# A change to a kernel

A Trainium2 kernel in Tile. Each change is traced through the code before it is run; then its result is given, and at the end why.

## The inputs

From the reference program:

~~~python
D_MODEL = 1024
BATCH = 1
SEQ = 1024
DEPTH = 2
N_MIXERS = 2
CONV_WIDTH = 31
POOL_WINDOWS = (2, 4, 8, 16)
N_POOL_GROUPS = len(POOL_WINDOWS)
POOL_GROUP_DIM = D_MODEL // N_POOL_GROUPS
D_FF = ((8 * D_MODEL // 3 + 255) // 256) * 256
N_ADA = 6
EPS = 1e-6
N_CONV_LAYERS = (DEPTH + 1) // 2
N_POOL_LAYERS = DEPTH // 2
kernel_name = "hybrid_conformer_conv_multiscale_pool_trunk"
_drawn_inputs = setup_inputs
def setup_inputs(seed: int = 0) -> dict:
    key = jax.random.key(seed)
    ks = iter(jax.random.split(key, 32))
    D, F = D_MODEL, D_FF
    nrm = lambda shape, s: jax.random.normal(next(ks), shape, jnp.float32) * s
    return {
        "x": nrm((BATCH, SEQ, D), 1.0),
        "c": nrm((BATCH, D), 1.0),
        "ada_w": nrm((DEPTH, D, N_ADA * D), 0.5 * D ** -0.5),
        "ada_b": nrm((DEPTH, N_ADA * D), 0.01),
        "norm_mix_g": 1.0 + nrm((DEPTH, D), 0.02),
        "norm_ffn_g": 1.0 + nrm((DEPTH, D), 0.02),
        "conv_w1": nrm((N_CONV_LAYERS, D, 2 * D), D ** -0.5),
        "conv_b1": nrm((N_CONV_LAYERS, 2 * D), 0.01),
        "conv_wdw": nrm((N_CONV_LAYERS, CONV_WIDTH, D), CONV_WIDTH ** -0.5),
        "conv_bdw": nrm((N_CONV_LAYERS, D), 0.01),
        "conv_ln_g": 1.0 + nrm((N_CONV_LAYERS, D), 0.02),
        "conv_ln_b": nrm((N_CONV_LAYERS, D), 0.01),
        "conv_w2": nrm((N_CONV_LAYERS, D, D), D ** -0.5),
        "conv_b2": nrm((N_CONV_LAYERS, D), 0.01),
        "pool_w": nrm((N_POOL_LAYERS, N_POOL_GROUPS, POOL_GROUP_DIM, POOL_GROUP_DIM), POOL_GROUP_DIM ** -0.5),
        "pool_ls": 1.0 + nrm((N_POOL_LAYERS, D), 0.02),
        "ffn_w_gate": nrm((DEPTH, D, F), D ** -0.5),
        "ffn_w_up": nrm((DEPTH, D, F), D ** -0.5),
        "ffn_w_down": nrm((DEPTH, F, D), F ** -0.5),
        "final_g": 1.0 + nrm((D,), 0.02),
    }
def setup_inputs(seed=0):
    import zlib
    import numpy as np
    out = dict(_drawn_inputs(seed))
    spreads = {}
    factors = {'ada_b': 2.817,
     'norm_mix_g': 3.078,
     'norm_ffn_g': 2.879,
     'conv_b1': 8.0,
     'conv_bdw': 5.308,
     'conv_ln_g': 3.871,
     'conv_ln_b': 8.0,
     'conv_b2': 5.964,
     'pool_ls': 4.758,
     'final_g': 2.836}
    for name, (base, spread) in spreads.items():
        noise = np.random.default_rng([zlib.crc32(name.encode()), seed]).standard_normal(out[name].shape)
        drawn = base * np.exp(spread * noise) if base else spread * noise
        out[name] = __import__('jax').numpy.asarray(drawn.astype(out[name].dtype))
    for name, factor in factors.items():
        out[name] = (out[name] * factor).astype(out[name].dtype)
    return out
~~~

## The kernel

This version passes the check below. Parts that the changes do not touch are left out, as marked.

~~~python
import math
from contextlib import ExitStack, contextmanager
import concourse.bass as bass
import concourse.tile as tile
from concourse import mybir
from concourse.masks import make_identity
from concourse._compat import with_exitstack
F32 = mybir.dt.float32
F32R = mybir.dt.float32r
I32 = mybir.dt.int32
AF = mybir.ActivationFunctionType
ALU = mybir.AluOpType
MUL, ADD, SUB = ALU.mult, ALU.add, ALU.subtract
P = 128
D = 1024
S = 1024
KT = D // P
F = 2816
NF = F // P
DEPTH = 2
CW = 31
HALO = CW - 1
WINDOWS = (2, 4, 8, 16)
PHALO = max(WINDOWS) - 1
ALIGN = 32
EPS = 1e-6
CHUNKS = ((0, 512), (512, 512))
CENTRED = (0, 2, 3, 1, 5, 6, 4, 7)
ENDS = ((0, 256), (256, 256))
GROUP = 2
W_BUFS = 9
RAW_BUFS = 4
ADA_BUFS = 2
BANKS = 6
FIRST = 4
SHARED = (5, 6)
PHASED = (7,)
PH = 4
SHIFTS = 8
# ... lines 40 to 51 stand in the diff
PREPARED = 120
PLAIN, UNTIL = 4, 18
WHOLE = 8
GATE_SLOTS = (6, 9, 12, 14, 17, 19, 22, 24)
T2_AT, T3_AT = ((0, 1), (0, 1), (1, 0), (0, 1)), ((1, 0), (1, 0), (0, 1), (1, 0))
TURNED = ((27,), (22, 25, 26, 29))
UP_SLOTS = (3, 6, 9, 11, 14, 17, 20, 23)
OUT_AT = 5
DELAY = {"stats": 2.75, "spread": 1.5}
DELAY_FIRST = {"stats": 2.75, "spread": 2.6}
DELAY_AMONG = {"stats": 2.75, "spread": 4.2}
DELAY_BEHIND = {"stats": 8, "spread": 4}
_COLS = {}
_n = 0
for _name, _w in (
    ("ada_b", DEPTH * 6 * KT), ("norm_mix_g", DEPTH * KT), ("norm_ffn_g", DEPTH * KT),
    ("conv_b1", 2 * KT), ("conv_bdw", KT), ("conv_ln_g", KT), ("conv_ln_b", KT), ("conv_b2", KT),
    ("c", KT), ("pool_ls", KT), ("final_g", KT), ("conv_wdw", CW * KT),
):
    _COLS[_name] = _n
    _n += _w
NVEC = _n
class Chunk:
    def __init__(self, i):
        self.i = i
        self.t0, self.n = CHUNKS[i]
        self.width = HALO + self.n
        self.made = 0
PRICES = {
    "V": {"": (0.07, 0.00104, 0.06)},
    "G": {"": (0.15, 0.0021, 0.06), "tensor_scalar": (0.2, 0.0009, 0.06), "memset": (0.06, 0.0, 0.0), "tensor_copy": (0.2, 0.0, 0.0)},
    "S": {"": (0.1, 0.00083, 0.09)},
}
class Engine:
    def __init__(self, eng, key, clock, prices, order):
        self.eng, self.key, self.clock, self.prices, self.order = eng, key, clock, prices, order
        self.spent = 0.0
    def price(self, name, n, scalars=0):
        fixed, each, scalar = self.prices.get(name, self.prices[""])
        return fixed + n * each + scalars * scalar
    def __getattr__(self, name):
        def issue(out, *args, **kw):
            n = math.prod(out.shape[1:])
            scalars = sum(1 for a in (*args, *kw.values()) if n > 1 and hasattr(a, "shape") and a.shape[-1] == 1)
            cost = self.price(name, n, scalars)
            self.clock[self.key] = max(self.clock[self.key], self.clock["PE"]) + cost
            self.spent += cost
            self.last = self.order(getattr(self.eng, name)(out, *args, **kw))
            return self.last
        return issue
@with_exitstack
def trunk(ctx, tc, xT, c, vec, ada, adan, w1, w2, wgu, wdn, wpl, wph, out):
    nc = tc.nc
    ctx.enter_context(tc.manual_schedule(engines={mybir.EngineType.PE}))
    clock = {"PE": 0.0, "V": 0.0, "G": 0.0, "S": 0.0}
    V_ = Engine(nc.vector, "V", clock, PRICES["V"], lambda i: order(i))
    G_ = Engine(nc.gpsimd, "G", clock, PRICES["G"], lambda i: order(i))
    S_ = Engine(nc.scalar, "S", clock, PRICES["S"], lambda i: order(i))
    engines = {"V": V_, "G": G_, "S": S_}
    last_mm, fixed = [None], [0.0025]
    synced = mybir.DependencyInfo(mybir.DependencyClass.Sync, mybir.DependencyReason.DATA)
    behind = [False]
    edge = mybir.DependencyInfo(mybir.DependencyClass.NoSync, mybir.DependencyReason.DATA)
    def matmul(out, lhsT, rhs, start, stop, **kw):
        n = out.shape[-1]
        clock["PE"] += n / 2400 * (1 if rhs.dtype == F32R else 4) + fixed[0]
        last_mm[0] = nc.tensor.matmul(out, lhsT, rhs, start=start, stop=stop, **kw).ins.name
    def order(ins):
        if behind[0] and last_mm[0] is not None:
            tc.add_manual_dep(ins.ins, last_mm[0], edge, reason="behind the products")
        return ins
    class Dma:
        def dma_start(self, *a):
            return order(nc.sync.dma_start(*a))
    sync = Dma()
    last_load = [None]
    def load_next(dst, src):
        d = nc.sync.dma_start(dst, src)
        if last_load[0] is not None:
            tc.add_manual_dep(d.ins, last_load[0], edge, reason="loads in order")
# ... lines 132 to 137 left out
    slots = ctx.enter_context(tc.tile_pool(name="slots", bufs=2 * KT))
    wts = ctx.enter_context(tc.tile_pool(name="wts", bufs=W_BUFS))
    raws = ctx.enter_context(tc.tile_pool(name="raws", bufs=RAW_BUFS))
    tmp = ctx.enter_context(tc.tile_pool(name="tmp", bufs=2))
    ps = ctx.enter_context(tc.tile_pool(name="ps", bufs=BANKS, space=bass.MemoryType.PSUM))
# ... lines 143 to 154 left out
        before = {k: engines[k].spent for k in "VG"}
# ... lines 156 to 181 left out
    class Task:
# ... lines 183 to 186 left out
        def step(self, e):
            if e != "V" or self.done or clock["PE"] < self.until and not forced[0]:
                return False
            try:
                if self.mark is None:
                    self.mark = clock["PE"] - V_.spent
                said = next(self.gen)
                if said == "wait":
                    return False
                if said in LOAD:
                    self.until = clock["PE"] + LOAD[said]
                    if said == "mean":
# ... lines 199 to 208 left out
    def slot(ch, name, dt=F32R):
        return slots.tile([P, ch.n], dt, tag=f"s{ch.i}", name=nm(name))
# ... lines 211 to 218 left out
    def bank(name):
        return ps.tile([P, 512], F32, tag="mm", name=nm(name))
    def spare_bank(name):
        return ps.tile([P, 512], F32, tag="ca", name=nm(name), bufs=2)
    alt = [0]
    def output(name, spread):
        if spread:
            alt[0] += 1
            if alt[0] % 4 == 0:
                return spare_bank(name)
        return bank(name)
# ... lines 230 to 236 left out
        return raws.tile([P, D], dt, tag="wide", name=nm(name), bufs=1)
# ... lines 238 to 242 left out
    crow = raws.tile([P, D], F32, tag="raw", name="crow")[0:1]
# ... lines 244 to 271 left out
        w = raws.tile([P, D], F32, tag="ada", name=nm("adaw"), bufs=ADA_BUFS)
        sync.dma_start(w, src)
        return w
    def ada_task(l, js):
        def gen():
            todo = [(j, k) for j in js for k in range(KT)]
            ws = [ada_load(ada[(l * 6 + j) * KT + k]) for j, k in todo[:ADA_BUFS]]
            for i, (j, k) in enumerate(todo):
                yield "next" if lax[0] else "slow"
# ... lines 281 to 302 left out
            eng.tensor_tensor(dst, dst, V(g, lk, n), op=MUL)
        elif j in (2, 5):
            dst = (gate_m if j == 2 else gate_f)[:, lk : lk + n]
            eng.tensor_scalar(dst, m, 1.0, None, op0=ADD)
            if j == 2 and l % 2 == 1:
                eng.tensor_tensor(dst, dst, V("pool_ls", k, n), op=MUL)
    Q = D // 4
    def ada_columns(js):
        todo = [(j, k) for j in js for k in range(KT)]
        src = lambda j, k: adan[k, :, (j - 2) * D : (j - 1) * D]
        ws = [ada_load(src(*t)) for t in todo[:ADA_BUFS]]
        rows, done = None, iter(())
        for i, (j, k) in enumerate(todo):
            if i % ADA_BUFS == 0:
                yield "late" if i == 0 else "second" if i == ADA_BUFS else "load"
                next(done, None)
                if k == 0:
                    acc = bank("ada")
                if rows is not None:
                    done, rows = columns_done(j - 1, rows, acc[:, Q : Q + KT]), None
                    next(done)
            w = ws.pop(0)
            for g in range(4):
                matmul(acc[32 * g : 32 * g + 32, :Q], ccols[:, k, :], w[:, g * Q : g * Q + Q], start=k == 0, stop=k == KT - 1)
            clock["PE"] -= 1.3
            if i % ADA_BUFS == ADA_BUFS - 1:
                ws += [ada_load(src(*t)) for t in todo[i + 1 : i + 1 + ADA_BUFS]]
            if k == KT - 1:
                rows = tmp.tile([P, Q], F32, tag="rows", name=nm("rows"), bufs=1)
                S_.copy(rows, acc[:, :Q])
                if hold[0] is not None:
                    tc.add_manual_dep(S_.last.ins, st["silu"], edge, reason="behind the gate")
        held_back.append((j, rows))
    held_back = []
    def columns_done(j, rows, cols):
        for h in range(2):
            matmul(cols[:, 4 * h : 4 * h + 4], rows[:, h * P : h * P + P], quarters, start=True, stop=True)
        yield
        m = mod[:, j * KT : (j + 1) * KT]
        V_.tensor_tensor(m.rearrange("p (q h) -> p q h", h=2), cols[:, :KT].rearrange("p (h q) -> p q h", h=2),
                         V("ada_b", j * KT, KT).rearrange("p (q h) -> p q h", h=2), op=ADD)
        ada_gains(0, j, 0, KT, G_)
        ada_done.add((0, j))
    def shift(l, j, k):
        b = (l * 6 + j) * KT + k
        return mod[:, b : b + 1]
    copies, hold = [], [None]
    scaled_taps = []
    def copied(ins):
        copies.append(ins)
        if hold[0] is not None:
            tc.add_manual_dep(ins, hold[0], edge, reason="behind the squares")
    def load_weight(src, n=D, load=nc.sync.dma_start, summed=False, low=None):
        raw = raws.tile([P, D], F32, tag="raw", name=nm("raw"))[:, :n]
        as_src = lambda t: t if len(src.shape) == 2 else t.rearrange("p (a b) -> p a b", a=src.shape[1])
        load(as_src(raw), src)
        hi, lo = (wts.tile([P, D], F32R, tag="w", name=nm("w"))[:, :n] for _ in range(2))
        S_.copy(hi, raw)
        copied(S_.last.ins)
        if summed:
            S_.activation(lo, raw, AF.Copy, scale=-1.0)
            copied(S_.last.ins)
            order(nc.gpsimd.dma_start(as_src(lo), src, accum_op=ADD))
            clock["G"] = max(clock["G"], clock["PE"]) + 1.0
            return hi, lo
        (low or either(n)).tensor_tensor(lo, raw, hi.bitcast(F32), op=SUB)
        return hi, lo
    def products(out, wt, k, act, first, last, o=0, n=None):
        wk = slice(k * P, (k + 1) * P)
        for i, (wp, a) in enumerate(((0, 0), (0, 1), (1, 0))):
            cols = act[a][:, o : o + n] if n else act[a]
            matmul(out, wt[wp][:, wk], cols, start=first and i == 0, stop=last and i == 2)
    def rsqrt(v, y, t):
        V_.tensor_scalar(y.bitcast(I32), v.bitcast(I32), 1, None, op0=ALU.logical_shift_right)
        V_.tensor_scalar(y.bitcast(I32), y.bitcast(I32), -1, 0x5F3759DF, op0=MUL, op1=ADD)
        yield
        for _ in range(3):
            V_.tensor_tensor(t, v, y, op=MUL)
            yield
            V_.scalar_tensor_tensor(t, t, -0.5, y, op0=MUL, op1=MUL)
# ... lines 383 to 391 stand in the diff
        count = n // P
        yield "stats"
        b = bank("var")
        parts = (acc, *more)
        cover[0]()
        for j, part in enumerate(parts):
            for i in range(count):
                matmul(b[:, i : i + 1], part[:, i * P : (i + 1) * P], ones[:, 0:1], start=not more or i + j == 0,
                       stop=part is parts[-1], **({"skip_group_check": True} if more else {}))
        warm(warmed)
        cover[1]()
        v, t = b[:, :count], b[:, 16 : 16 + count]
        V_.tensor_scalar(v, v, EPS, None, op0=ADD)
        col = tmp.tile([P, 16], F32, tag=tag, name=nm("col"), bufs=1)[:, :count]
        yield from rsqrt(v, col, t)
        yield "spread"
        r = spare_bank("rstd") if "taps_done" in st else bank("rstd")
        for i in range(count):
            matmul(r[:, i * P : (i + 1) * P], col[:, i : i + 1].broadcast_to([P, P]), ident, start=True, stop=True)
        warm(0 if more else warmed)
        cover[2]()
        r = r[:, :n]
        if not keep:
            return r
        held = temp(n, "ny", 2)
        S_.copy(held, r)
        return held
    class Squares:
        def __init__(self, ch, psum=False):
            self.ch, self.acc, self.psum = ch, None, psum
        def add(self, k):
            ch = self.ch
            if self.acc is None:
                self.acc = bank("acc") if self.psum else temp(ch.n, "acc", 2)
                S_.activation(self.acc, x[ch.i][k], AF.Square)
            else:
                sq = temp(ch.n)
                S_.activation(sq, x[ch.i][k], AF.Square)
                was = self.acc
                if self.psum and k == KT - 1:
                    self.acc = temp(ch.n, "acc", 2)
                V_.tensor_tensor(self.acc, was, sq, op=ADD)
    def sum_sq(srcs, n, into=None):
        acc = None
        for s in srcs:
            if acc is None:
                acc = temp(n, "acc", 2) if into is None else into[:, :n]
                S_.activation(acc, s, AF.Square)
            else:
                sq = temp(n)
                S_.activation(sq, s, AF.Square)
                V_.tensor_tensor(acc, acc, sq, op=ADD)
            yield
        return acc
    def xsub(ch, k, o, n):
        return x[ch.i][k][:, o : o + n]
    def rms(ch, keep=False):
        acc = yield from sum_sq(x[ch.i], ch.n)
        return (yield from mean_rsqrt(acc, ch.n, keep))
    def now(gen):
        while True:
            try:
                next(gen)
            except StopIteration as e:
                return e.value
    def modulated(ch, l, ffn, h, rstd, k, lows=None):
        lk = l * KT + k
        t = temp(ch.n)
        sc = (scale_f if ffn else scale_m)[:, lk : lk + 1]
        sh = shift(l, 3 if ffn else 0, k)
        V_.scalar_tensor_tensor(t, x[ch.i][k], sc, rstd, op0=MUL, op1=MUL)
        if lows and k > 1:
            tc.add_manual_dep(V_.last.ins, lows[k - 2], edge, reason="in the products' order")
        hi, lo = h[k]
        S_.activation(hi, t, AF.Identity, bias=sh)
        V_.scalar_tensor_tensor(lo, t, sh, hi.bitcast(F32), op0=ADD, op1=SUB)
        if lows is not None:
            lows.append(V_.last.ins.name)
    def norm(ch, l, ffn, key, keep=False, squares=None, **kw):
        h = [(slot(ch, "hhi"), slot(ch, "hlo")) for _ in range(KT)]
# ... lines 472 to 490 left out
    def run_units(cap, early):
# ... lines 492 to 495 left out
        def ahead():
            held = sum(cost(w) for w in loaded) + used[0] + reserve[0]
            while queue and (held + cost(queue[0]) <= cap or not loaded or isinstance(queue[0], Pair) and all(
# ... lines 499 to 503 left out
                else:
                    loaded.append(w.load() if isinstance(w, Pair) else load_weight(w, summed=True))
# ... lines 506 to 538 left out
    def conv_in(*todo, later=False):
        def emit(take):
            got = {}
            for each in todo:
# ... lines 543 to 551 left out
                b = [bank("a"), bank("g")]
# ... lines 553 to 565 left out
        tiles = list(dict.fromkeys(e[1] for e in todo if isinstance(e, tuple)))
        unit(emit, *[w1[p, i] for p in tiles for i in range(2)])
    def conv_split(ch, p, early):
        def emit(take):
            conv_u(ch, p)
            a, g = spare_bank("a"), spare_bank("g")
# ... lines 572 to 577 left out
            def part(ks):
                for k in ks:
                    products(g, wt, k, st["h", ch.i][k], k == 0, k == KT - 1)
            part(range(early))
            st["split"] = part
# ... lines 583 to 585 left out
    class Taps:
        def __init__(self, ch, p):
            self.ch, self.p, self.done, self.urgent = ch, p, False, False
            self.next, self.acc, self.part, self.busy = 0, None, None, 0
            tasks.append(self)
        def step(self, e):
# ... lines 592 to 597 left out
            if self.next < CW - 1:
                if e == "V" and self.acc is None and sum(isinstance(t, Taps) and t.acc is not None for t in tasks) >= 2:
                    return False
                if e == "G":
                    if self.acc is None and self.part is None and sum(isinstance(t, Taps) and t.part is not None for t in tasks) >= 2:
                        return False
                    if self.next >= CW - 3:
                        return False
                j = self.next
                self.next += 1
                if e == "V":
                    src = u[:, j : j + n]
                    if self.acc is None:
                        self.acc = spare_bank("ca")
# ... lines 612 to 619 left out
                elif self.part is None:
                    self.part = window(n, "pa")
                    G_.tensor_scalar(self.part, u[:, j : j + n], w(j), 0.0, op0=MUL, op1=ADD)
                    if st.get("behind norm"):
                        tc.add_manual_dep(G_.last.ins, st.pop("behind norm"), synced, reason="behind the norm")
                else:
# ... lines 626 to 628 left out
                    G_.tensor_tensor(self.part, self.part, pr, op=ADD)
# ... lines 630 to 632 left out
            if self.part is not None:
                V_.tensor_tensor(self.acc, self.part, self.acc, op=ADD)
# ... lines 635 to 641 left out
    class Phased:
        def __init__(self, i):
            self.i, self.p = i, PHASED[i]
        def load(self):
# ... lines 646 to 651 left out
        def forward(self):
            u = st["u", 0, self.p][:, : PH * PHLEN].rearrange("p (s q) -> p q s", q=PH)
            self.u = []
            for h in range(2):
                b = bank("ph")
# ... lines 657 to 664 left out
        def conv(self):
            b = bank("pc")
# ... lines 667 to 672 left out
        def back(self):
            b = bank("pz")
# ... lines 675 to 688 left out
    def centred(vs, mean, n):
        held = temp(n, "ny", 2)
        S_.copy(held, mean)
        for k in range(KT):
            if k % 3 == 1:
                G_.tensor_tensor(vs[k], vs[k], held, op=SUB)
            else:
                V_.tensor_tensor(vs[k], vs[k], mean, op=SUB)
# ... lines 697 to 726 left out
    def layer_norm_silu(ch):
# ... lines 728 to 735 left out
        yield "stats" if ch.i else "mean"
        b = bank("mean")
# ... lines 738 to 761 left out
    def conv_out(ch, squares, behind=None):
# ... lines 763 to 768 left out
        def emit_of(ds):
            def emit(take):
                del copies[:]
                wts = [take() for _ in ds]
                bs = [bank("y") for _ in ds]
# ... lines 774 to 813 left out
        bufs = [window(end, "win") for _ in range(2 if w > 2 else 1)]
# ... lines 815 to 849 left out
    def ffn_p1(ch, l, f, pick, soon=False, home=None, first=0):
        def emit(take):
# ... lines 852 to 859 left out
            with tc.high_priority(offset=first):
                gated(ch, f, outs, soon, home=home)
        return emit, (wgu[l, f, 0], wgu[l, f, 1])
    def gated(ch, f, outs, soon=False, held=None, home=None):
        if home is None:
            hi, lo = st["g", ch.i, f] = gslots(ch)
        elif home == "wide":
# ... lines 867 to 869 left out
            g = raws.tile([P, D], F32R, tag="ada", name=nm("gpair"), bufs=ADA_BUFS)
            st.setdefault("G", []).append(g)
            hi, lo = st["g", ch.i, f] = g[:, FRONT], g[:, BACK]
        t = temp(ch.n) if held is None and home is None else temp(ch.n, "ny", 2)
# ... lines 874 to 965 left out
    class Pair:
        def __init__(self, ch, l, f, which):
            self.ch, self.l, self.f, self.which, self.made = ch, l, f, which, None
        def load(self):
            self.raws, self.srcs = [], []
            for i in range(2):
                raw = raws.tile([P, D], F32, tag="raw", name=nm("raw"))
# ... lines 973 to 1017 left out
        S_.activation(lo, raw, AF.Copy, scale=-1.0)
# ... lines 1019 to 1025 left out
    class Downs:
# ... lines 1027 to 1032 left out
                self.raw = raws.tile([P, D], F32, tag="raw", name=nm("raw")).rearrange("p (f d) -> p f d", f=2)
                src = wdn[self.l, self.fs[0] : self.fs[0] + 2].rearrange("f p d -> p f d")[:, :, self.dps[0] * 2 * P : (self.dps[1] + 1) * 2 * P]
                nc.sync.dma_start(self.raw, src)
        def load(self, dp):
# ... lines 1037 to 1051 left out
        def slot(self, out=None):
            d = self.todo.pop(0)
            self.load(d // 2)
# ... lines 1055 to 1061 left out
            if d % 2 == 0:
                self.load(d // 2 + 1)
            pace()
    def ffn_pair(ch, l, me, following, downs, later, plain_first=False):
        def emit(take):
# ... lines 1067 to 1080 left out
            if downs is not None:
                downs.load(downs.dps[0])
            if later is not None:
                later.fetch()
            a, e = bank(name), bank(name)
# ... lines 1086 to 1116 left out
            if later is not None:
                later.load(later.dps[0])
# ... lines 1119 to 1140 left out
    def alone(downs, later=None):
        def emit(take):
            if later is not None:
                later.fetch()
            while downs.todo:
                downs.slot(lambda n: output(n, True))
                if later is not None and len(downs.todo) == 4:
                    later.load(later.dps[0])
            reserve[0] = 0
        return emit, ()
    def ffn_mixed(ch, l, plain, until, at_end=False, beside=None):
        soon = plain == 2
        before = []
# ... lines 1154 to 1159 left out
        for i, f in enumerate(range(plain - 2, until - 2, 2)):
            first, second = Downs(ch, l, (f, f + 1), (0, 1)), Downs(ch, l, (f, f + 1), (2, 3))
            for at, d in ((2 * i + 1, first), (2 * i + 2, second)):
# ... lines 1163 to 1175 left out
        paired.append((lambda take: last.load(last.dps[1]), ()))
# ... lines 1177 to 1220 left out
    class JointDowns(Downs):
# ... lines 1222 to 1224 left out
        def slot(self, out=None):
            d, ch = self.todo.pop(0)
            self.load(d // 2)
            wt = self.tiles[d // 2]
            b = (out or spare_bank)("dn")
# ... lines 1230 to 1234 left out
            if d % 2 == 0:
                self.load(d // 2 + 1)
# ... lines 1237 to 1286 left out
    def streamed(name, home):
        got = []
        for k in range(KT // 2):
            tiles = [slot(home, name) for _ in range(2)]
# ... lines 1291 to 1294 left out
    def joint_unit(l, me, following, downs, later, first=False, last=False):
        def emit(take):
# ... lines 1297 to 1305 left out
            a, left, right = bank(name), bank(name), bank(name)
# ... lines 1307 to 1311 left out
            def block(out, part, acts, start):
                for k, act in enumerate(acts):
                    cols = slice(k * P, (k + 1) * P)
                    for i, (wp, x_) in enumerate(((0, 0), (0, 1), (1, 0))):
                        matmul(out, w[part][wp][:, cols], act[x_], start=start and k + i == 0, stop=k == half - 1 and i == 2,
# ... lines 1317 to 1352 left out
            if later is not None:
                later.load(later.dps[0])
# ... lines 1355 to 1370 left out
            else:
# ... lines 1372 to 1379 left out
                for t, home, (ch, f) in zip((ra, qa, rb, qb), st["G"], ((A, 0), (A, 1), (B, 0), (B, 1))):
                    hi, lo = home[:, FRONT], home[:, BACK]
# ... lines 1382 to 1386 left out
    def ffn_joint(l, start):
# ... lines 1388 to 1394 left out
        def begin(take):
            mates[0].front()
            for each in mine[0]:
                for dp in each.dps:
                    each.load(dp)
# ... lines 1400 to 1404 left out
        (second,), (final,) = mine[-2:]
        return us, [alone(second, final), alone(final)]
    def ending(ch, l, fs):
# ... lines 1408 to 1431 left out
        def emit(take):
# ... lines 1433 to 1435 left out
            for s, (o, n) in enumerate(ENDS):
# ... lines 1437 to 1439 left out
                for d in range(KT):
                    if d % 2 == 0:
                        banks = {q: bank("dn") for q in (d, d + 1)}
# ... lines 1443 to 1455 left out
                    if d == 3 or d >= 6:
                        next(behind_it, None)
# ... lines 1458 to 1461 left out
                next(behind_it)
# ... lines 1463 to 1473 left out
    spread_c = [bank("c") for _ in range(2)]
# ... lines 1475 to 1507 left out
    warm(WARM[0])
    b = bank("var")
    count = A.n // P
    for i in range(count):
# ... lines 1512 to 1514 left out
    at = behind_that(summed, "while the tensor engine sums")
    gain_of(0)
    v, t = b[:, :count], b[:, 16 : 16 + count]
    V_.tensor_scalar(v, v, EPS, None, op0=ADD)
    at = behind_that(at, "in order")
    col = tmp.tile([P, 16], F32, tag="col1", name=nm("col"), bufs=1)[:, :count]
    now(rsqrt(v, col, t))
    rooted = V_.last.ins.name
    warm(WARM[1])
    r = bank("rstd")
    for i in range(count):
        matmul(r[:, i * P : (i + 1) * P], col[:, i : i + 1].broadcast_to([P, P]), ident, start=True, stop=True)
    warm(WARM[2])
    rstd_a = temp(A.n, "ny", 2)
    h_a = st["h", 0] = [(slot(A, "hhi"), slot(A, "hlo")) for _ in range(KT)]
    fb = [bank("first") for _ in range(BANKS)] + [spare_bank("first") for _ in range(2 * FIRST - BANKS)]
    for k in range(KT + 1):
# ... lines 1532 to 1535 left out
        if k > 0:
            dot = V_.last.ins.name
            if k > 1:
                V_.scalar_tensor_tensor(h_a[k - 1][1], t, mod[:, k - 1 : k], h_a[k - 1][0].bitcast(F32), op0=ADD, op1=SUB)
                if k < KT:
                    behind_that(dot, "the scalar engine's part takes that long")
# ... lines 1542 to 1544 left out
        if k < KT:
# ... lines 1546 to 1560 left out
            else:
                first_hi = S_.last.ins.name
                raw = raws.tile([P, D], F32, tag="raw", name=nm("raw"))
# ... lines 1564 to 1566 left out
                S_.copy(rstd_a, r)
                tc.add_manual_dep(S_.last.ins, first_hi, edge, reason="the first tile reads the bank")
                V_.tensor_tensor(wt[1], raw, wt[0].bitcast(F32), op=SUB)
                at = behind_that(t_last, "in order")
                V_.scalar_tensor_tensor(h_a[0][1], t, mod[:, 0:1], h_a[0][0].bitcast(F32), op0=ADD, op1=SUB)
                lo_last = behind_that(at, "in order")
    for e in clock:
        clock[e] = max(clock.values())
    fixed[0] = 0.0135
    early = []
    for i in range(2):
        early.append(load_weight(w1[FIRST, i], load=load_next))
        for k in range(EARLY_X + i, KT, 2):
            load_next(x[1][k], xT[:, k, B.t0 : B.t0 + B.n])
    acc_b = temp(B.n, "acc", 2)
    for k in range(KT):
        sq = window(B.n, "sq") if k else acc_b
        S_.activation(sq, x[1][k], AF.Square)
        if k:
            (G_ if k < EARLY_X else V_).tensor_tensor(acc_b, acc_b, sq, op=ADD)
    for p in range(FIRST):
        conv_u(A, p)
        conv_glu(A, p, fb[2 * p], fb[2 * p + 1])
    st["taps", 0], st["taps", 1] = [False] * KT, [False] * KT
    T = {}
    def put(name, gen, urgent=False, **kw):
        def emit(take):
            T[name] = Task(gen(), urgent, **kw)
        unit(emit)
    def need(*names):
        unit(lambda take: finish(*(T[n] for n in names)))
    def taps(ch, *ps):
        def emit(take):
            for p in ps:
                T["taps", ch.i, p] = Taps(ch, p)
        unit(emit)
    def ada_need(*names):
        def emit(take):
            while not all(n in ada_done for n in names):
                forced[0] = True
                t = T["ada", names[0][0]]
                e = "V"
                if not step(t, e):
                    raise RuntimeError("nothing moves")
            forced[0] = False
        unit(emit)
    def ada_first(take):
        T["ada", 0] = Task(ada_columns((2, 3, 4)), False, 0)
        T["ada", 0].free = True
    unit(ada_first)
    def norm_first():
        squares = Squares(B)
        squares.acc = acc_b
        yield "settle"
        yield from norm(B, 0, False, ("h", 1), squares=squares)
    unit(lambda take: T.__setitem__("norm_b", Task(norm_first(), True, delay=DELAY_FIRST)))
    taps(A, *range(FIRST))
    for p in range(FIRST, SHARED[0]):
        conv_in((A, p))
    ph = Phased(0)
    conv_in(*[(A, p) for p in SHARED], None, *[(B, p) for p in SHARED])
    conv_in((A, KT - 1), ph.load, (B, KT - 1), ph.forward)
    put("ln_a", lambda: layer_norm_silu(A), True)
    rest = list(range(SHARED[0]))
    for p in rest[:-1]:
        conv_in((B, p), later=p == rest[-2])
        if p < 2:
            unit(lambda take, piece=(ph.conv, ph.back)[p]: piece())
    unit(lambda take: finish(*(T["taps", 0, p] for p in range(KT) if p not in PHASED)))
    conv_split(B, rest[-1], EARLY_K)
    unit(lambda take: finish(T["ada", 0]))
    need("ln_a")
    unit(lambda take: [conv_glu(*each) for each in st.pop("glus")])
    sq_a = Squares(A)
    gates = ada_columns((5,))
    def spread_held(take):
        now(columns_done(*held_back.pop(), bank("adac")))
    gates_on = lambda *a: next(gates, None)
    conv_out(A, sq_a, {2: spread_held, 3: gates_on, 5: gates_on})
    def norm_split(take):
# ... lines 1647 to 1653 stand in the diff
    unit(lambda take: st.__setitem__("hi", S_.last.ins.name))
    unit(lambda take: (hold.__setitem__(0, None), stretch.__setitem__(0, STRETCH), fixed.__setitem__(0, 0.0025), reserve.__setitem__(0, 0)))
    unit(lambda take: conv_glu(*st.pop("behind"), st.pop("hi")))
    unit(lambda take: st.__setitem__("behind norm", V_.last.ins.name))
    taps(B, *range(KT))
    put("ln_b", lambda: layer_norm_silu(B))
    fa = ffn(A, 0, False)
    fa[:GROUP + 1] = [ffn_first(A, 0, gates_on), own(fa[GROUP])]
    for i, (e, ws) in enumerate(fa):
        if i == len(fa) - OUT_B:
            need("ln_b")
            sq_b = Squares(B)
            conv_out(B, sq_b)
            unit(lambda take: T.__setitem__("norm_bf", Task(norm(B, 0, True, ("h", 1), squares=sq_b), True)))
        if i == GROUP:
            unit(spread_held)
            unit(lambda take: T.__setitem__(("ada", 1), ada_task(1, range(6))))
        unit(e, *ws)
        if i == 0:
            unit(lambda take: (gates_on(), hold.__setitem__(0, st["silu"])))
        if i == 1:
            unit(lambda take: hold.__setitem__(0, None))
    need("norm_bf")
    unit(lambda take: stretch.__setitem__(0, 1.0))
    def pool_stats(ch, into=None):
        acc = yield from sum_sq(x[ch.i], ch.n, into)
        steps = st["spread", ch.i] = mean_rsqrt(acc, ch.n, True, "col2")
        for said in steps:
            if said == "spread":
                break
            yield said
    def pool(ch):
        st["mx"] = True
        yield from pool_h(ch, 1)
        for k in range(KT):
            yield from pool_mixed(ch, k)
    unit(lambda take: (lax.__setitem__(0, True), st.__setitem__("taps_done", True)))
    def add(us):
        for e, ws in us:
            unit(e, *ws)
    def pooled(us, ch, out_at):
        if ch.i == 0:
            ada_need((1, 0), (1, 1), (1, 2))
        put(("pool", ch.i), lambda: pool(ch))
        for i, (e, ws) in enumerate(us):
            if i == out_at:
                need(("pool", ch.i))
                squares = Squares(ch)
                for q in range(2):
                    pool_out(ch, 1, q, squares)
                if ch.i == 0:
                    ada_need((1, 3), (1, 4), (1, 5))
                put(("nf", ch.i), lambda: norm(ch, 1, True, ("hn", ch.i), True, squares), True, delay=DELAY_AMONG)
            unit(e, *ws)
        need(("nf", ch.i))
        unit(lambda take: st.__setitem__(("h", ch.i), st["hn", ch.i]))
    def put_eager(name, gen):
        def emit(take):
            T[name] = Task(gen(), False, 0)
            T[name].eager = True
            for _ in range(2):
                step(T[name], "V")
        unit(emit)
    def paired(ch, us):
        need(("T", ch.i))
        add(us)
    before, pairs, rest = ffn_mixed(B, 0, PLAIN, UNTIL)
    put(("T", 1), lambda: combined(B))
    add(before[:2])
    put(("stats", 0), lambda: pool_stats(A))
    add(before[2:])
    need(("stats", 0))
    paired(B, pairs)
    pooled(rest[:-1], A, OUT_AT)
    def stats_whole(ch):
        acc = yield from sum_sq(x[ch.i], ch.n)
        st["rstd", ch.i] = yield from mean_rsqrt(acc, ch.n, True, "col2")
    def given(key):
        return st.pop(key)
        yield
# ... lines 1734 to 1743 left out
    for f in range(0, WHOLE, 2):
        home = lambda f: "pair" if f + 2 >= WHOLE else "wide" if f + 3 == WHOLE else None
        p1 = lambda f: ffn_p1(A, 1, f, True, f > 3, home(f), LATER if f > 3 else 0)
# ... lines 1747 to 1769 left out
    before, pairs, rest = ffn_mixed(B, 1, 2, WHOLE, True, ("final_a", lambda: final(A)))
# ... lines 1771 to 1776 left out
def kernel(x, c, ada_w, ada_b, norm_mix_g, norm_ffn_g, conv_w1, conv_b1, conv_wdw, conv_bdw, conv_ln_g,
# ... lines 1778 to 1781 left out
    A = lambda a: np.ascontiguousarray(np.asarray(a))
# ... lines 1783 to 1823 left out
~~~

## The check

Each version is built for the chip and then run in the instruction-level simulator with its race detector on. The run must end, and the outputs must be finite and agree with the reference within bounds. A version can fail by a data race, a semaphore race, a deadlock, NaN or inf, wrong values, a read of memory that it has not written, or a refusal by the build. The simulator fills memory that was never written with NaN and refuses most reads of bytes that still belong to an earlier tile. Tile gives a tile its slot at its first write; tiles of one tag take their slots in the order in which the code first writes them, while other ready work may be reordered; a deadlock over slots is found when the kernel is built. The race detector takes semaphore waits and drains, with what follows from them, as order. Queue order serves between TensorE's matmuls and transposes, except in the row-tile case below; on another engine it does not order a compute instruction's write after an earlier compute instruction's read, whatever the distance. It also counts as data races, when nothing orders them, two engines on one PSUM bank and 32-partition quadrant, reads included; two matmuls from different row tiles of one tiling mode into one bank and quadrant; and two Pool instructions in which different Q7 cores both read or both write the same 16 partitions, the cores being counted from each operand's start partition. A wait on an engine's compute instruction covers its earlier compute instructions. Most reads of SBUF or PSUM bytes last written under another tensor's name are refused, padding included.

## Change 1, to the kernel above

~~~diff
--- before.py
+++ after.py
@@ -40,12 +40,12 @@
 PHTAPS = 29
 PHLEN = 135
 OUT_B = 3
-LOAD = {"load": 9.0, "late": 5.0, "second": 11.0, "settle": 8.0, "mean": 8.5, "slow": 18.0, "next": 4.0}
+LOAD = {"load": 9.0, "late": 5.0, "second": 11.0, "settle": 8.0, "mean": 11.0, "slow": 18.0, "next": 4.0}
 AHEAD = 4
 STRETCH = 1.35
 LATER = 300
 WARM = (22, 10, 6)
-COVER, EARLY_K, COVER_K = 4, 2, (5, 8)
+COVER, EARLY_K, COVER_K = (2, 2, 4), 3, (5, 8)
 FREE = 4
 EARLY_X = 4
 WARM_LAST = 5
@@ -383,9 +383,9 @@
             yield
             V_.scalar_tensor_tensor(y, t, 1.5, y, op0=ADD, op1=MUL)
             yield
-    def warm(count):
+    def warm(count, home=None):
         if count:
-            idle = spare_bank("idle")
+            idle = (home or spare_bank)("idle")
             for _ in range(count):
                 matmul(idle[:, :P], ones, ones, start=True, stop=True)
     def mean_rsqrt(acc, n, keep=False, tag="col1", warmed=0, more=(), cover=(int, int, int)):
@@ -1647,7 +1647,7 @@
         part = st.pop("split")
         ends = EARLY_K, *COVER_K, KT
         pieces = [range(ends[i], ends[i + 1]) for i in range(3)]
-        cover = (lambda: (gates_on(), part(pieces[0])), lambda: part(pieces[1]), lambda: (part(pieces[2]), warm(COVER)))
+        cover = (lambda: (gates_on(), part(pieces[0]), warm(COVER[0], bank)), lambda: (part(pieces[1]), warm(COVER[1], bank)), lambda: (part(pieces[2]), warm(COVER[2], bank)))
         T["norm_a"] = Task(norm(A, 0, True, ("h", 0), squares=sq_a, cover=cover), True)
     unit(norm_split)
     need("norm_a")
~~~

### Trace

1. The hunks in order.
   - `LOAD["mean"]` goes from 8.5 to 11.0; `COVER` goes from the integer 4 to the tuple `(2, 2, 4)`; `EARLY_K` goes from 2 to 3; `COVER_K` stays `(5, 8)`.
   - `warm(count, home=None)` takes its bank from `home or spare_bank`, so from tag "mm" (`BANKS = 6`) when `home` is `bank`, and otherwise from tag "ca" (`bufs=2`).
   - The three `cover` callables of `norm_split` each end in `warm(COVER[i], bank)`; formerly only the third warmed, on tag "ca".

2. `LOAD["mean"]`. `self.until = clock["PE"] + LOAD[said]` holds the task back on a modelled clock, and `step` returns False until then "and not forced[0]". Can the longer delay stall the build? `need("ln_a")` stands after `conv_split`; the body of `finish` is left out, but the guard shows that `forced` bypasses `until`. The delay shifts emission only. Tile derives the waits from whatever order is emitted.

3. `EARLY_K`. `conv_split(B, rest[-1], EARLY_K)` runs `part(range(early))`, now k = 0, 1, 2. Then `ends = EARLY_K, *COVER_K, KT` = (3, 5, 8, 8), with pieces range(3,5), range(5,8), range(8,8). Union with the early part: 0..7, each once. `products(g, wt, k, ..., k == 0, k == KT - 1)` gives start at k=0, i=0 in the early part and stop at k=7, i=2 in the second piece. The group opens and closes once. The third piece was empty before as well.

4. Do the k=2 operands exist early? `st["h", ch.i][k]` for B is the full list from `norm` with KT pairs, and earlier `conv_in((B, p))` units multiplied B's tiles already. `wt[wp][:, wk]` slices a [P, D] weight; columns 256..383 are within 1024. Whether the weight tile is fully loaded is Tile's tracked dependency. The tile `h[1][2]` must live until read; that holds more easily when the read is earlier.

5. Other uses of `COVER`. Its printed uses are only the `cover` line; it is now indexed 0, 1, 2 in a tuple of three. The other printed `warm` calls are `warm(WARM[0])`, `warm(WARM[1])`, `warm(WARM[2])`, `warm(warmed)` and `warm(0 if more else warmed)`; all pass one argument and keep `home=None`. `bank` takes one name, so `(home or spare_bank)("idle")` is a legal call. Is `bank` rebound locally? In `norm_split` the printed name refers to the function defined in `trunk`.

6. Slots on tag "mm". In `mean_rsqrt`: `b = bank("var")` is allocated, then `cover[0]()` runs before b's first write. Cover 0 is `gates_on()`, the piece, then `warm(2, bank)`. So the idle tile is first written before `b`, whose slot follows. Could "mm" tiles in code order wait on a later release? An idle tile is only written by PE matmuls and never read; its release depends on those two matmuls alone.

7. What holds "mm" banks at that point? `sq_a = Squares(A)` with `psum=False` takes a temp for `acc`. `ada_columns((5,))` may hold `acc = bank("ada")` across k, one bank. `conv_split` uses `spare_bank` for a and g, so both "ca" banks are held. The y banks of `conv_out` are evacuated by instructions emitted before the norm, and nothing printed makes them wait on the idle tile. Live at cover 0: ada, idle, then var: 3 of 6.

8. At cover 1, after the sums, `warm(2, bank)` takes another idle; `b` stays live through `rsqrt`, since `v` and `t` sit in it. Then `r = bank("rstd")`, as "taps_done" is set only later. Cover 2 adds one more idle after the rstd matmuls. Live peak is ada, var or rstd, and an idle: 3 of 6, with earlier idles released as their matmuls retire. On PE the schedule is manual, so an idle tile waiting for a slot could block PE. The prior tiles y and mean have V or S readers emitted earlier, and an idle has no reader; the ada bank may stay held, one of six. No cycle appears.

9. The old case was tighter: the third cover's `warm` took tag "ca" while a and g were held by `conv_split`. By cover 2 all products of g are issued, but the `conv_glu(*st.pop("behind"), st.pop("hi"))` that frees them comes after `unit(norm_split)`, and the lines defining "behind" are left out. Moving the idle to "mm" removes that dependence.

10. PSUM and readiness. The idle write is `matmul(idle[:, :P], ones, ones, start=True, stop=True)`, [128,128] fp32, 512 bytes of a bank, whole-array, `ones` long written. The Trainium skill's PSUM page says `first_mm` clears bits over the whole bank; the idle bank is its own slot, since two live tiles have distinct slots, so the open group in `g` keeps its bits. The cover 0 warm precedes the var group's start; the cover 1 warm follows its stop. Nobody reads idle, so unwritten columns do no harm. Re-use of a slot after V or S reads gets a Tile wait, covering bank collisions.

11. Forecast: a pass. The riskiest new access is the idle write on "mm" while var is open; it closes on `bank("idle")` being a separate tile of six slots, released by its own matmuls. The remaining doubt is the slot order against unseen `conv_out` lines.

Verdict before the run: it passes the check (chance of passing: 85 in 100).

### Result

The version passed the check. It also gave the right result on a Trainium2 chip.

## Why change 1 passed

A near version deadlocked:

~~~text
DeadlockException: Deadlock detected!
Tile adaw_522_2798 (needed by I-2799, InstDMACopy from kernel.py::125) is waiting for a slot of tag 'ada' of pool 'raws' (bufs=2); all of that tag's slots are held by adaw_491_2633, adaw_492_2635.
Tile idle_493_2643 (needed by I-2644, InstMatmult from kernel.py::118) is waiting for a slot of tag 'ca' of pool 'ps' (bufs=2); all of that tag's slots are held by a_388_2180, g_389_2181.
Tile raw_551_2945 (needed by I-2946, InstDMACopy from kernel.py::358) is waiting for a slot of tag 'raw' of pool 'raws' (bufs=4); all of that tag's slots are held by raw_506_2717, raw_539_2914, raw_542_2920, raw_546_2936.
[cut]
~~~

From that version to this one:

~~~diff
--- before.py
+++ after.py
@@ -384,7 +384,7 @@
             V_.scalar_tensor_tensor(y, t, 1.5, y, op0=ADD, op1=MUL)
             yield
-    def warm(count):
+    def warm(count, home=None):
         if count:
-            idle = spare_bank("idle")
+            idle = (home or spare_bank)("idle")
             for _ in range(count):
                 matmul(idle[:, :P], ones, ones, start=True, stop=True)
@@ -1648,5 +1648,5 @@
         ends = EARLY_K, *COVER_K, KT
         pieces = [range(ends[i], ends[i + 1]) for i in range(3)]
-        cover = (lambda: (gates_on(), part(pieces[0]), warm(COVER[0])), lambda: (part(pieces[1]), warm(COVER[1])), lambda: (part(pieces[2]), warm(COVER[2])))
+        cover = (lambda: (gates_on(), part(pieces[0]), warm(COVER[0], bank)), lambda: (part(pieces[1]), warm(COVER[1], bank)), lambda: (part(pieces[2]), warm(COVER[2], bank)))
         T["norm_a"] = Task(norm(A, 0, True, ("h", 0), squares=sq_a, cover=cover), True)
     unit(norm_split)
~~~

The place most likely to break is the first cover. `conv_split` takes `a` and `g` with `spare_bank`, so both "ca" slots (`bufs=2`) are held while `g` is still accumulating: 0..2 are issued early, 3 and 4 in `pieces[0]`, 5..7 in `pieces[1]`. TensorE is on `manual_schedule`, so its instructions keep the code's order.

The near version put `warm(COVER[0])` between `pieces[0]` and `pieces[1]` with the default `spare_bank`. Its message shows `idle_493_2643` waiting for tag 'ca', held by `a_388_2180` and `g_389_2181`. The code gives the cycle: `g` cannot be finished and read until `pieces[1]` runs, and `pieces[1]` stands behind the idle matmul. The 'ada' and 'raw' waits in the message are likely consequences.

`warm(COVER[0], bank)` prevents this: the idle tile goes to "mm", six slots, and waits for neither `a` nor `g`. Only three lines differ from the near version: the `def warm` line, the `idle =` line and the `cover =` line.

Of the three covers, the kernel before the change warmed only in the third, on "ca", after the last products of `g` and the `rstd` matmuls. What releases the slots therefore likely needed no TensorE work behind the idle tile; the lines defining "behind" are left out.

The rule comes from the message and the check: a tile waits for a slot of its tag, and in-order TensorE work behind that wait cannot free it.

The trace in hindsight. The forecast was right. Steps 7 and 8 decided it: step 7 noted that `conv_split` holds both "ca" banks, and step 8 named the danger of an idle tile blocking the manually scheduled TensorE. Step 9 compared only with the old third cover; it did not say that "ca" at the first cover would stand before `pieces[1]`, which is the cycle the near version shows. The counts hold: pieces 3..4, 5..7 and empty, with `g` covering 0..7 once. Steps 7 and 8 rest partly on left-out lines of `conv_out` and `norm` for which "mm" tiles are still live, step 2 on the unprinted body of `finish`. The pass settles the doubt about slot order in this build.

To carry over. When filler matmuls are moved earlier in a manually ordered TensorE stream, check whether every slot of their PSUM tag is held by a tile that cannot be finished, read and released without TensorE work that stands later in that stream.
